# A change to a kernel

A Trainium2 kernel in Tile. Each change is traced through the code before it is run; then its result is given, and at the end why.

## The inputs

From the reference program:

~~~python
D_MODEL = 1024
BATCH = 1
SEQ = 512
DEPTH = 2
DEC_BATCH = 1
DEC_SEQ = 32
PAST_LEN = 256
CHUNK = 64
N_LEFT_CHUNKS = 8
N_BAND = N_LEFT_CHUNKS + 1
BAND_ROWS = N_LEFT_CHUNKS * CHUNK
HEAD_DIM = 64
N_HEADS_A = 8
W_A = N_HEADS_A * HEAD_DIM
REL_CLIP = 128
N_HEADS_B = 8
W_B = N_HEADS_B * HEAD_DIM
W_C = 512
N_BLOCKS_C = 8
BLOCK_C = W_C // N_BLOCKS_C
CONV_W = 4
LRU_C = 8.0
PLE_DIM = 256
N_BRANCH = 3
ROPE_BASE = 10000.0
ALPHA = (2 * DEPTH) ** 0.25
BETA = (8 * DEPTH) ** -0.25
LN_EPS = 1e-5
NEG_INF = -1e30
SPLITS = [W_A] * 4 + [W_B] * 4 + [W_C] * 2 + [D_MODEL] * 3
N_IN = sum(SPLITS)
kernel_name = 'hybrid_chunk_stream_encoder_step'
_drawn_inputs = setup_inputs
def setup_inputs(seed: int = 0) -> dict:
    key = jax.random.key(seed)
    ks = iter(jax.random.split(key, 32))
    def nrm(shape, scale):
        return jax.random.normal(next(ks), shape, jnp.float32) * scale
    rows = min(BAND_ROWS, PAST_LEN)
    a0 = jax.random.uniform(next(ks), (DEPTH, W_C), jnp.float32, 0.9, 0.999)
    sig = a0 ** (1.0 / LRU_C)
    return {
        'x_prompt': nrm((BATCH, SEQ, D_MODEL), 1.0),
        'x_sample': nrm((DEC_BATCH, DEC_SEQ, D_MODEL), 1.0),
        'p_prompt': nrm((DEPTH, BATCH, SEQ, PLE_DIM), 1.0),
        'p_sample': nrm((DEPTH, DEC_BATCH, DEC_SEQ, PLE_DIM), 1.0),
        'cache_k_a': nrm((DEPTH, DEC_BATCH, rows, N_HEADS_A, HEAD_DIM), 1.0),
        'cache_v_a': nrm((DEPTH, DEC_BATCH, rows, N_HEADS_A, HEAD_DIM), 1.0),
        'state_ret': nrm((DEPTH, DEC_BATCH, N_HEADS_B, HEAD_DIM, HEAD_DIM), 0.5),
        'state_conv': nrm((DEPTH, DEC_BATCH, CONV_W - 1, W_C), 1.0),
        'state_lru': nrm((DEPTH, DEC_BATCH, W_C), 0.5),
        'w_in': nrm((DEPTH, D_MODEL, N_IN), D_MODEL ** -0.5),
        'rel_table': nrm((DEPTH, N_HEADS_A, 2 * REL_CLIP + 1), 0.5),
        'gn_gain': 1.0 + nrm((DEPTH, W_B), 0.1),
        'conv_w': nrm((DEPTH, CONV_W, W_C), CONV_W ** -0.5),
        'conv_b': nrm((DEPTH, W_C), 0.02),
        'w_gate_a': nrm((DEPTH, N_BLOCKS_C, BLOCK_C, BLOCK_C), BLOCK_C ** -0.5),
        'b_gate_a': nrm((DEPTH, W_C), 0.02),
        'w_gate_x': nrm((DEPTH, N_BLOCKS_C, BLOCK_C, BLOCK_C), BLOCK_C ** -0.5),
        'b_gate_x': nrm((DEPTH, W_C), 0.02),
        'lru_lambda': jnp.log(sig) - jnp.log1p(-sig),
        'w_branch': nrm((DEPTH, N_BRANCH, W_A, D_MODEL), (W_A ** -0.5) * BETA),
        'w_out': nrm((DEPTH, D_MODEL, D_MODEL), (D_MODEL ** -0.5) * BETA),
        'ln_gain': 1.0 + nrm((DEPTH, D_MODEL), 0.05),
        'ln_bias': nrm((DEPTH, D_MODEL), 0.02),
        'w_ple': nrm((DEPTH, PLE_DIM, D_MODEL), PLE_DIM ** -0.5),
        'w_ple_gate': nrm((DEPTH, D_MODEL, D_MODEL), D_MODEL ** -0.5),
    }
def setup_inputs(seed=0):
    import zlib
    import numpy as np
    out = dict(_drawn_inputs(seed))
    spreads = {}
    factors = {'cache_k_a': 8.0,
     'cache_v_a': 7.447,
     'rel_table': 8.0,
     'gn_gain': 7.822,
     'b_gate_a': 8.0,
     'b_gate_x': 7.785}
    for name, (base, spread) in spreads.items():
        noise = np.random.default_rng([zlib.crc32(name.encode()), seed]).standard_normal(out[name].shape)
        drawn = base * np.exp(spread * noise) if base else spread * noise
        out[name] = jnp.asarray(drawn.astype(out[name].dtype))
    for name, factor in factors.items():
        out[name] = (out[name] * factor).astype(out[name].dtype)
    return out
~~~

## The kernel

This version passes the check below. Parts that the changes do not touch are left out, as marked.

~~~python
from contextlib import ExitStack
import numpy as np
import concourse.bass as bass
import concourse.tile as tile
from concourse import mybir
from concourse._compat import with_exitstack
F32 = mybir.dt.float32
F32R = mybir.dt.float32r
AF = mybir.ActivationFunctionType
ALU = mybir.AluOpType
MUL, ADD, SUB = ALU.mult, ALU.add, ALU.subtract
L = 2
D = 1024
NP, NS = 512, 32
N = NP + NS
H2 = N // 2
SPANS = ((0, 288), (288, N))
MM0 = 512 - SPANS[0][1]
TILES = ((0, 128), (128, 256), (256, 288), (288, 416), (416, N))
TILES_OF = ((0, 1, 2), (3, 4))
PAST = 256
HB = 64
ALPHA = float((2 * L) ** 0.25)
EPS = 1e-5
NEG = -1e30
BRANCH = {"A": 0, "B": 1, "C": 2}
COL0 = {"qa": 0, "ka": 512, "va": 1024, "za": 1536, "qb": 2048, "kb": 2560, "vb": 3072, "zb": 3584,
        "xr": 4096, "zc": 4608, "gA": 5120, "gB": 6144, "gC": 7168}
def layer_units():
    u = [[("pl", f)] for f in range(8)]
    u += [[("xr", 0), ("xr", 1)], [("wg", 0)], [("xr", 2)], [("xr", 3)]]
    u += [[("va", t)] for t in range(4)]
    for t in range(4):
        u += [[("qa", t)], [("ka", t)]]
    u += [[(k, t)] for k in ("kb", "vb", "qb") for t in range(4)]
    for br in "CAB":
        u += [[("z" + br.lower(), t)] for t in range(4)]
        for f in range(8):
            u += [[("g" + br, f)], [("b" + br, f)]]
    u += [[(k, f)] for k in ("wo", "pg") for f in range(8)]
    return u
def blocks_of(kind):
    return 2 if kind == "pl" else 4 if kind[0] == "b" else 8
UNITS = layer_units()
BLOCKS = [(kind, t, k) for g in UNITS for k in range(blocks_of(g[0][0])) for kind, t in g]
NB = len(BLOCKS)
NCH = NB // 8
AT = {k: BLOCKS.index((k, 0, 0)) for k in ("xr", "wg", "pg")}
LEAD = 8
HELD = (6, 2)
WARM = 16
PACE = {
    "turn": 2, "tk": 1, "bc0": 3, "bc1": 4, "x": 5,
    "va0": 5, "va": 3, "step": 8, "attn_end": 17, "at1": 3, "at2": 2, "at3": 3, "sample": 11, "sa1": 4, "sa2": 4,
    "sa3": 3, "lt0": 2, "lt00": 8, "lt1": 8, "lt2": 5, "lt3": 3, "lru0": 3, "lru1": 3, "lru2": 1, "lru3": 3,
    "rope1": 6, "rope2": 5, "rope3": 3, "tok": 2, "kv": 4, "mu": 2, "mu2": 2, "dec": 2, "rs": 2, "y1": 3,
    "y2": 1, "y3": 1, "gn": 8, "gn1": 2, "gn2": 6, "gn3": 2}
VEC = {"va": 0, "tok": 0, "p0": 0, "p1": 0, "pt": 0, "kv": 0, "pv": 1, "yb": 0}
C_ID, C_O64, C_O1K, C_MK = 0, 128, 256, 384
C_COS, C_SIN = 512, 512 + N
C_XQ = C_SIN + N
C_XK = C_XQ + 4 * 128
C_G128, C_G32 = C_XK + 4 * 128, C_XK + 4 * 128 + 4
NC_ = C_G32 + 4
P_CW, P_CB, P_BA, P_BX, P_LAM, P_GN, P_LG, P_LB = 0, 16, 20, 24, 28, 32, 36, 44
P_SC, P_SL = 52, 64
P_S0 = 68
NPAR = P_S0 + 256
def constants():
    c = np.zeros((128, NC_), np.float32)
    c[:, C_ID:C_ID + 128] = np.eye(128)
    c[:64, C_O64:C_O64 + 64] = 1 / 64
    c[64:, C_O64 + 64:C_O64 + 128] = 1 / 64
    c[:, C_O1K:C_O1K + 128] = 1 / 1024
    inv = (np.float32(10000.0) ** (-np.arange(32, dtype=np.float32) / np.float32(32))).astype(np.float32)
    pos = np.concatenate([np.arange(NP), PAST + np.arange(NS)]).astype(np.float32)
    ang = (pos[None, :] * inv[:, None]).astype(np.float32).astype(np.float64)
    c[:, C_COS:C_COS + N] = np.tile(np.cos(ang), (4, 1))
    c[:, C_SIN:C_SIN + N] = np.concatenate([-np.sin(ang), np.sin(ang)] * 2)
    lg = np.log1p(-np.exp2(-5.0 - np.arange(8))).astype(np.float32).astype(np.float64)
    i = np.arange(128)
    c[:, C_MK:C_MK + 128] = i[None, :] >= i[:, None]
    for h in range(8):
        rows = slice(64 * (h % 2), 64 * (h % 2) + 64)
        p = h // 2
        c[rows, C_XQ + p * 128:C_XQ + (p + 1) * 128] = np.exp(lg[h] * (i + 1.0))[None]
        c[rows, C_XK + p * 128:C_XK + (p + 1) * 128] = np.exp(-lg[h] * (i + 1.0))[None]
        c[rows, C_G128 + p] = np.exp(lg[h] * 128.0)
        c[rows, C_G32 + p] = np.exp(lg[h] * 32.0)
    return c
def bc(ap, dims):
    return bass.AP(ap.tensor, ap.offset, [ap.ap[0], *dims])
@with_exitstack
def encoder(ctx: ExitStack, tc, xT, pT, W, RB, KC, VC, PAR, CST, LGB, o_y, o_k, o_v, o_rp, o_rs, o_cv, o_lr):
    nc = tc.nc
    V, S, G, T, Q = nc.vector, nc.scalar, nc.gpsimd, nc.tensor, nc.sync
    pool = lambda name, bufs, **k: ctx.enter_context(tc.tile_pool(name=name, bufs=bufs, **k))
# ... lines 98 to 102 left out
    sm = pool("sm", 6)
    qs = pool("qs", 1)
    PS = bass.MemoryType.PSUM
    ps_mm = pool("ps_mm", 2, space=PS)
# ... lines 107 to 109 left out
    def sl(name, dt=F32, shape=(128, 4, N)):
        return slab.tile(list(shape), dt, tag="slab", name=name)
    def tmp(name, shape=(128, N)):
        return tp_.tile(list(shape), F32, tag="tmp", name=name)
    def psum(kind):
        if kind == "mm":
            return ps_mm.tile([128, 1024], F32, tag="mm", name="mm")
        return {"sc": ps_sc, "tp": ps_tp, "pv": ps_pv}[kind].tile([128, 512], F32, tag=kind, name=kind)
    cst = cp.tile([128, NC_], F32, name="cst")
    par = [cp.tile([128, NPAR], F32, name=f"par{l}") for l in range(L)]
    eps = cp.tile([128, 1], F32, name="eps")
    sp = cp.tile([128, 2, L, 4], F32, name="sp")
    zero = cp.tile([128, H2], F32R, name="zero")
    mhalf = cp.tile([128, 3], F32, name="mhalf")
    bst = cp.tile([128, L, 5, 3, 6], F32, name="bst")
    lnst = cp.tile([128, L, 2, 15], F32, name="lnst")
    warm = cp.tile([128, 1], F32, name="warm")
    o64 = cp.tile([128, 128], F32R, name="o64")
# ... lines 128 to 130 left out
    def add(job, delay=1):
        jobs.append([job, clock[0] + delay])
    def tick():
        clock[0] += 1
        stream()
        for j in list(jobs):
            while j[1] <= clock[0]:
                d = next(j[0], None)
                if d is None:
                    jobs.remove(j)
                    break
                j[1] = clock[0] + d
    def need(env, key):
        while key not in env:
            assert jobs, key
            tick()
    raw, parts, held = {}, {}, {}
    at = {"load": 0, "split": 0, "use": 0, "more": 0}
    def load(pieces=1, between=lambda: None):
        c = at["load"]
        while c in held:
            c += 1
        if c < L * NCH:
            t = wr.tile([128, 8, 128], F32, tag="raw", name="raw")
            raw[c] = t
            for k in range(0, 8, 8 // pieces):
                Q.dma_start(out=t[:, k:k + 8 // pieces, :], in_=W[c // NCH, c % NCH, :, k:k + 8 // pieces, :])
                if k == 0:
                    between()
            at["load"] = c + 1
    def split(n, h, lo):
        t = raw[n // 8][:, n % 8:n % 8 + 2]
        S.copy(h, t)
        V.tensor_tensor(lo, t, h.bitcast(F32), SUB)
        parts[n // 2] = (h, lo)
    def hold(n):
        held[n // 8] = sl("held", F32R, (128, 2, 8, 128))
        return [[held[n // 8][:, i, k:k + 2] for i in range(2)] for k in range(0, 8, 2)]
    def stream(lead=LEAD):
        while at["split"] < L * NB and at["split"] <= at["use"] + at["more"] + lead:
            n = at["split"]
            kind, f, k = BLOCKS[n % NB]
            if n // 2 not in parts:
# ... lines 174 to 177 left out
                else:
                    h = wp.tile([128, 2, 128], F32R, tag="wh", name="wh")
                    lo = wp.tile([128, 2, 128], F32R, tag="wl", name="wl")
# ... lines 181 to 184 left out
    def split_ahead(l):
        for c in range((l + 1) * NCH, (l + 1) * NCH + (AT["xr"] + 16) // 8):
            t = wr.tile([128, 8, 128], F32, tag="raw", name="raw")
            raw[c] = t
            Q.dma_start(out=t, in_=W[c // NCH, c % NCH])
            views = hold(8 * c)
            yield 8
            for i, v in enumerate(views):
                split(8 * c + 2 * i, *v)
                yield 3
    def block(ps, xh, xl, first, last, hfs=(0, 1), n=None):
        if n is None:
            n = at["use"]
            at["use"] += 1
        h, lo = parts[n // 2]
        for i, (w, x) in enumerate(((h, xh), (h, xl), (lo, xh))):
            for hf in hfs:
                a, b = SPANS[hf]
                T.matmul(ps[:, MM0 + a:MM0 + b], lhsT=w[:, n % 2, :], rhs=x[:, a:b],
                         start=first and i == 0, stop=last and i == 2)
    def copy(what, c=0):
        v = VEC[what]
        return V.tensor_copy if v == 1 or v == 2 and c % 2 else S.copy
    def hilo(h, lo, src):
        S.copy(h, src)
        V.tensor_tensor(lo, src, h.bitcast(F32), SUB)
    def busy(n):
        ps = psum("mm")
        for _ in range(n):
            T.matmul(ps[:, :H2], lhsT=zero[:, :128], rhs=zero, start=True, stop=True)
# ... lines 215 to 217 left out
    def ple_load(l):
        pr = sl("pr")
        ple_in[l] = (pr, sl("phl", F32R))
        for k in range(2):
            Q.dma_start(out=pr[:, k], in_=pT[l, :, k])
    def ple_split(l):
        pr, p2 = ple_in[l]
        for k in range(2):
            hilo(p2[:, k], p2[:, 2 + k], pr[:, k])
# ... lines 227 to 230 left out
    V.memset(lnst, 0.0)
    S.copy(warm, eps)
    load(2, lambda: ple_load(0))
    for k in range(0, 8, 2):
        if k < 6:
# ... lines 236 to 256 left out
    def layer(l, env, nxt):
        pa = par[l]
        def pcol(c, t):
            return pa[:, c + t:c + t + 1]
        def flip(dst, src, c0, rows, eng):
            tp = psum("tp")
            for t in range(4):
                T.transpose(tp[:rows, t * 128:(t + 1) * 128], src[:, t, c0:c0 + rows], ident)
            eng(dst, tp[:rows])
        def tok_steps(src, tok, toks, d):
            for c in range(5):
                flip(tok[:, c] if c < 4 else toks, src, c * 128, 128 if c < 4 else NS, copy("va" if src is env["VA"] else "tok", c))
                yield d
        def bias_loads(p):
            for j in range(2):
                b = tmp("bias", (128, 512))
                Q.dma_start(out=b, in_=RB[l, 2 * p + j])
                env["bias", p, j] = b
        def va_job():
            tok, toks = sl("vatok", shape=(128, 4, 512)), tmp("vatoks", (NS, 512))
            yield from tok_steps(env["VA"], tok, toks, PACE["va"])
            env["vatok"], env["vatoks"] = tok, toks
        def exps(x, sc, b):
            s = sm.tile([128, 4], F32, tag="sst", name="sst")
            V.tensor_tensor_reduce(out=x, in0=sc, in1=b, scale=-1.0, scalar=3e38, op0=ADD, op1=ALU.min,
                                   accum_out=s[:, 0:1])
            S.activation(x, x, AF.Exp, bias=s[:, 0:1], scale=-1.0, accum_out=s[:, 1:2])
            return x, s
        def norm(x, s):
            V.reciprocal(s[:, 2:3], s[:, 1:2])
            V.tensor_scalar(x, x, s[:, 2:3], None, MUL)
        def attn_job():
            while not all(k in env for k in ("vatok", "gates", ("K", 0))):
                yield 2
            env["ya"] = sl("ya")
            bias_loads(0)
            yield 4
            for p in range(4):
                while ("K", p) not in env:
                    yield 2
                for j in range(2):
                    G.memset(env["bias", p, j][0:64, 448:512], NEG)
                for qs in ((0, 1), (2,), (3,)):
                    if qs[0] == 2 and p < 3:
                        bias_loads(p + 1)
                    add(attn_step(p, qs))
                    yield PACE["step"]
            yield PACE["attn_end"]
            env["ya1"] = True
        def attn_step(p, qs):
            QTh, QTl, KTh, KTl = (env[k] for k in ("QTh", "QTl", "KTh", "KTl"))
            scs, xs, todo = [psum("sc") for _ in range(2)], [], []
            o = 0
            now = [], []
            for j in range(2):
                xs.append(tmp("sx", (128, 512)))
            for i in qs:
                n = (i + 1) * 128
                for k, (q_, k_) in enumerate(((QTh, KTh), (QTl, KTh), (QTh, KTl))):
                    for j in range(2):
                        r = slice(64 * j, 64 * j + 64)
                        T.matmul(scs[j][:, o:o + n], lhsT=q_[r, p, i * 128:i * 128 + 128], rhs=k_[r, p, :n],
                                 start=k == 0, stop=k == 2)
                for j in range(2):
                    now[j].append((xs[j][:, o:o + n], scs[j][:, o:o + n], env["bias", p, j][:, 512 - n:]))
                o += n
            for j in range(2):
                for a in todo:
                    norm(*a)
                todo = [exps(*a) for a in now[j]]
                yield PACE["at1"]
            for a in todo:
                norm(*a)
            yield PACE["at2"]
            for j in range(2):
                tp = psum("tp")
                for c in range(0, o, 128):
                    T.transpose(tp[:, c:c + 128], xs[j][:, c:c + 128], ident)
                copy("p%d" % j)(xs[j][:, :o], tp[:, :o])
                yield PACE["at3"]
            if qs[0] == 0:
                env["pv"] = psum("pv")
            pv = env["pv"]
            o = 0
            for i in qs:
                for kt in range(i + 1):
                    for j in range(2):
                        h = 2 * p + j
                        T.matmul(pv[64 * j:64 * j + 64, i * 128:i * 128 + 128],
                                 lhsT=env["vatok"][:, kt, h * 64:h * 64 + 64], rhs=xs[j][:, o:o + 128],
                                 start=kt == 0, stop=kt == i)
                    o += 128
            if qs[-1] == 3:
                copy("pv")(env["ya"][:, p, :NP], pv)
        def sample_loads():
            t = sl("kvc", shape=(128, 4 * N))
            ks = t[:, :4 * (PAST + NS)].rearrange("p (a b) -> p a b", a=4)
            vc = t[:, 4 * (PAST + NS):].rearrange("p (a b) -> p a b", a=2)
            Q.dma_start(out=ks[:, :, :PAST], in_=KC[l])
            Q.dma_start(out=vc, in_=VC[l])
            V.tensor_copy(ks[:, :, PAST:], env["kn"])
            return ks, vc
        def sample_job():
            ks, vc = sample_loads()
            sb = [tmp("sb", (128, PAST + NS)) for _ in range(2)]
            for h in range(8):
                Q.dma_start(out=sb[h % 2][32 * (h // 2):32 * (h // 2) + 32],
                            in_=RB[l, h, 0:NS, 128:128 + PAST + NS])
            while "ya" not in env:
                yield 2
            yield PACE["sample"]
            xs = []
            for j in range(2):
                r = slice(64 * j, 64 * j + 64)
                sc = psum("sc")
                for p in range(4):
                    T.matmul(sc[32 * p:32 * p + 32, :PAST + NS], lhsT=env["qs"][r, p], rhs=ks[r, p],
                             tile_position=(64 * j, 32 * p))
                xs.append(exps(tmp("sx", (128, PAST + NS)), sc[:, :PAST + NS], sb[j]))
                yield PACE["sa1"]
            for x in xs:
                norm(*x)
            yield PACE["sa2"]
            pts = []
            for j in range(2):
                x = xs[j][0]
                tp = psum("tp")
                for kt in range(3):
                    rows = 128 if kt < 2 else NS
                    T.transpose(tp[:rows, kt * 128:(kt + 1) * 128], x[:, kt * 128:kt * 128 + rows], ident)
                x = tmp("PT", (128, 384))
                copy("pt")(x[:, :256], tp[:, :256])
                copy("pt")(x[:NS, 256:], tp[:NS, 256:384])
                pts.append(x)
                yield PACE["sa3"]
            pv = psum("sc")
            for p in range(4):
                for kt in range(3):
                    rows = 128 if kt < 2 else NS
                    for j in range(2):
                        h = 2 * p + j
                        hs = slice(h * 64, h * 64 + 64)
                        T.matmul(pv[64 * j:64 * j + 64, p * 32:p * 32 + 32],
                                 lhsT=vc[:, kt, hs] if kt < 2 else env["vatoks"][:, hs],
                                 rhs=pts[j][:rows, kt * 128 + p * 32:kt * 128 + p * 32 + 32],
                                 start=kt == 0, stop=kt == 2, tile_position=(0, 64 * j))
            V.tensor_copy(env["ya"][:, :, NP:], pv[:, :128].rearrange("p (a b) -> p a b", a=4))
            env["ya2"] = True
        W547 = NP + 3 + NS
        def lru_tile(t):
            if t == 0:
                env["lru"] = [sl("lru_r"), sl("lru_i"), sl("lru_a")]
            R, I, _ = env["lru"]
# ... lines 410 to 415 left out
            xch, xcl = (tp_.tile([128, W547], F32R, tag="tmp", name="xch") for _ in range(2))
            hilo(xch, xcl, xc)
            yield PACE["lt2"]
            for g in range(2):
                w, lo = ([parts[(l * NB + AT["wg"] + g * 4 + t) // 2][i][:, t % 2] for i in range(2)])
                ps = psum("sc"), psum("pv")
                for i, (wg, x) in enumerate(((w, xch), (w, xcl), (lo, xch))):
                    for p_, c0 in ((ps[0], 0), (ps[1], W547 - 274)):
# ... lines 424 to 435 left out
        def lru_job():
            R, I, A = env["lru"]
# ... lines 438 to 456 left out
            yield 2
            env["yc"] = y
            Q.dma_start(out=o_lr[l, :, :, 0:1], in_=y[:, :, NP - 1:NP])
            Q.dma_start(out=o_lr[l, :, :, 1:2], in_=y[:, :, N - 1:N])
        def rope_tile(key, t, x):
            a = env[key][:, t]
            sw = tmp("swap")
            for b in range(0, 128, 64):
                Q.dma_start(out=sw[b:b + 32], in_=a[b + 32:b + 64])
                Q.dma_start(out=sw[b + 32:b + 64], in_=a[b:b + 32])
            yield PACE["rope1"]
            V.tensor_tensor(a, a, cst[:, C_COS:C_COS + N], MUL)
            G.tensor_tensor(sw, sw, cst[:, C_SIN:C_SIN + N], MUL)
            yield PACE["rope2"]
            V.tensor_tensor(a, a, sw, ADD)
            w = cst[:, x + t * 128:x + (t + 1) * 128]
            e = a[:, :NP].rearrange("p (c i) -> p c i", c=4)
            G.tensor_tensor(e, e, bc(w, [[0, 4], [1, 128]]), MUL)
            G.tensor_tensor(a[:, NP:], a[:, NP:], w[:, :NS], MUL)
            yield PACE["rope3"]
            env[key, t] = True
        def ret_job():
            e3 = lambda ap: ap.rearrange("p (h e) -> p h e", e=64)
            while ("KB", 3) not in env or "ya1" not in env or "ya2" not in env:
                yield 2
            KB = env["KB"]
            vt, vts = sl("vbtok", shape=(128, 4, 512)), tmp("vbtoks", (NS, 512))
            yield from tok_steps(env["VB"], vt, vts, PACE["tok"])
            kt, kts = sl("kbtok", shape=(128, 4, 512)), tmp("kbtoks", (NS, 512))
            yield from tok_steps(KB, kt, kts, PACE["tok"])
            kv = sl("kv", shape=(128, 16, 64))
            std = sl("states", shape=(128, 16, 128))
            G.memset(std, 0.0)
            kvs = tmp("kvs", (128, 4, 64))
            for c in range(5):
                ps = psum("sc")
                for p in range(4):
                    for j in range(2):
                        hs = slice((2 * p + j) * 64, (2 * p + j) * 64 + 64)
                        T.matmul(ps[64 * j:64 * j + 64, p * 64:p * 64 + 64],
                                 lhsT=kt[:, c, hs] if c < 4 else kts[:, hs],
                                 rhs=vt[:, c, hs] if c < 4 else vts[:, hs], tile_position=(0, 64 * j))
                copy("kv")(kv[:, 4 * c:4 * c + 4] if c < 4 else kvs, ps[:, :256].rearrange("p (a b) -> p a b", a=4))
                yield PACE["kv"]
            mu = sm.tile([128, 64], F32, tag="mu", name="mu", bufs=1)
            vh = vt.rearrange("p c (h e) -> p (c h) e", e=64)
            for c in range(4):
                V.tensor_reduce(mu[:, 8 * c:8 * c + 8], vh[:, 8 * c:8 * c + 8], mybir.AxisListType.X, ADD)
                yield PACE["mu"]
            V.tensor_reduce(mu[:NS, 32:40], e3(vts), mybir.AxisListType.X, ADD)
            V.tensor_scalar(mu[:, :32], mu[:, :32], 1.0 / 64, None, MUL)
            V.tensor_scalar(mu[:NS, 32:40], mu[:NS, 32:40], 1.0 / 64, None, MUL)
            for c in range(4):
                e = vh[:, 8 * c:8 * c + 8]
                G.tensor_tensor(e, e, bc(mu[:, 8 * c:8 * c + 8], [[1, 8], [0, 64]]), SUB)
                yield PACE["mu2"]
            G.tensor_tensor(e3(vts), e3(vts), bc(mu[:NS, 32:40], [[1, 8], [0, 64]]), SUB)
            yield 2
            g128 = bc(cst[:, C_G128:C_G128 + 4], [[1, 4], [0, 64]])
            s0 = e3(pa[:, P_S0:P_S0 + 256])
            for c in range(4):
                e = kv[:, 4 * c:4 * c + 4]
                if c:
                    V.tensor_tensor(e, e, kv[:, 4 * c - 4:4 * c], ADD)
                V.tensor_tensor(e, e, g128, MUL)
                yield PACE["dec"]
            V.tensor_tensor(kvs, kvs, s0, ADD)
            V.tensor_tensor(kvs, kvs, bc(cst[:, C_G32:C_G32 + 4], [[1, 4], [0, 64]]), MUL)
            yield 3
            Q.dma_start(out=o_rp[l], in_=kv[:, 12:16])
            Q.dma_start(out=o_rs[l], in_=kvs)
            smu = mu[:, 40:56]
            V.tensor_reduce(smu[:, :12], kv[:, :12], mybir.AxisListType.X, ADD)
            V.tensor_reduce(smu[:, 12:], s0, mybir.AxisListType.X, ADD)
            V.tensor_scalar(smu, smu, 1.0 / 64, None, MUL)
            yield 3
            for j in range(2):
                r = slice(64 * j, 64 * j + 64)
                V.tensor_tensor(std[r, :12, 64 * j:64 * j + 64], kv[r, :12], bc(smu[r, :12], [[1, 12], [0, 64]]), SUB)
                V.tensor_tensor(std[r, 12:, 64 * j:64 * j + 64], s0[r], bc(smu[r, 12:], [[1, 4], [0, 64]]), SUB)
            yield 6
            while ("QB", 3) not in env or "ya1" not in env:
                yield 2
            QB = env["QB"]
            mask = cst[:, C_MK:C_MK + 128]
            ins = tmp("ins", (NS, 2, 4, 32))
            for j in range(2):
                r = slice(64 * j, 64 * j + 64)
                sc = psum("sc")
                for p in range(4):
                    T.matmul(sc[:NS, p * 32:p * 32 + 32], lhsT=KB[r, p, NP:], rhs=QB[r, p, NP:],
                             tile_position=(64 * j, 0))
                V.tensor_tensor(ins[:, j], sc[:NS, :128].rearrange("p (a b) -> p a b", a=4),
                                bc(mask[:NS, :NS], [[0, 4], [1, 32]]), MUL)
            yield 2
            for p in range(4):
                inn, scs = [], [psum("sc") for _ in range(2)]
                for c in range(4):
                    cc = slice(c * 128, c * 128 + 128)
                    for j in range(2):
                        r = slice(64 * j, 64 * j + 64)
                        T.matmul(scs[j][:, cc], lhsT=KB[r, p, cc], rhs=QB[r, p, cc])
                for sc in scs:
                    x = tmp("inner", (128, 512))
                    V.tensor_tensor(x.rearrange("p (c i) -> p c i", c=4), sc.rearrange("p (c i) -> p c i", c=4),
                                    bc(mask, [[0, 4], [1, 128]]), MUL)
                    inn.append(x)
                    yield PACE["y1"]
                yield PACE["y2"]
                pv = psum("pv")
                for c in range(4):
                    cc = slice(c * 128, c * 128 + 128)
                    for j in range(2):
                        h = 2 * p + j
                        T.matmul(pv[64 * j:64 * j + 64, cc], lhsT=vt[:, c, h * 64:h * 64 + 64], rhs=inn[j][:, cc],
                                 start=c == 0, stop=False)
                for c in range(1, 4):
                    cc = slice(c * 128, c * 128 + 128)
                    T.matmul(pv[:, cc], lhsT=std[:, (c - 1) * 4 + p], rhs=QB[:, p, cc], start=False, stop=c == 3)
                copy("yb")(QB[:, p, :NP], pv)
                yield PACE["y3"]
            pv = psum("pv")
            for q in range(4):
                for j in range(2):
                    h = 2 * q + j
                    T.matmul(pv[64 * j:64 * j + 64, q * 32:q * 32 + 32], lhsT=vts[:, h * 64:h * 64 + 64],
                             rhs=ins[:, j, q], start=q == 0, stop=False, tile_position=(0, 64 * j))
            for q in range(4):
                T.matmul(pv[:, q * 32:q * 32 + 32], lhsT=std[:, 12 + q], rhs=QB[:, q, NP:], start=False, stop=q == 3)
            S.copy(QB[:, :, NP:], pv[:, :128].rearrange("p (a b) -> p a b", a=4))
            yield 2
            env["yb_"] = QB
            for t in range(4):
                add(group_norm(t), 1 + PACE["gn"] * t)
        def group_norm(t):
            y = env["yb_"][:, t]
            sq = tmp("sq")
            S.activation(sq, y, AF.Square)
            yield PACE["gn1"]
            h, lo = (tp_.tile([128, N], F32R, tag="tmp", name="sqh") for _ in range(2))
            hilo(h, lo, sq)
            yield PACE["gn2"]
            ps = psum("sc"), psum("sc")
            for hf in range(2):
                for i, x in enumerate((h, lo)):
                    T.matmul(ps[hf][:, :H2], lhsT=o64, rhs=x[:, hf * H2:(hf + 1) * H2], start=i == 0, stop=i == 1)
            for hf in range(2):
                S.activation(sq[:, hf * H2:(hf + 1) * H2], ps[hf][:, :H2], AF.Sqrt, bias=eps)
            for c in range(0, N, 136):
                yield PACE["gn3"]
                V.reciprocal(sq[:, c:c + 136], sq[:, c:c + 136])
            yield 1
            G.tensor_tensor(y, y, sq, MUL)
# ... lines 610 to 613 left out
        def span(hf):
            return slice(0, N) if hf is None else slice(*SPANS[hf])
        last = l == L - 1
        def rt(f, hf):
            return env["r", f // 4][:, f % 4, span(hf)]
        bs = bst[:, l]
        def turn(ps, c, f0, f1):
            a, b = TILES[c]
            for f in range(f0, f1):
                T.transpose(ps[:b - a, f % 4 * 128:f % 4 * 128 + 128], env["r", f // 4][:, f % 4, a:b], ident)
        def stats(ps, c, i, f0, f1):
            n = TILES[c][1] - TILES[c][0]
            V.bn_stats(bs[:n, c, i], ps[:n, f0 % 4 * 128:(f1 - 1) % 4 * 128 + 128])
        def stats_job(hf, q):
            for c in range(5) if hf is None else TILES_OF[hf]:
                n = TILES[c][1] - TILES[c][0]
                ps = psum("sc")
                turn(ps, c, 4 * q, 4 * q + 4)
                stats(ps, c, q, 4 * q, 4 * q + 4)
                if last:
                    env["tk", c, q] = tmp("tk", (128, 512))
                    S.copy(env["tk", c, q][:n], ps[:n])
                yield PACE["tk"]
            if q:
                add(ln_job(hf), 0)
        def stats_end(t):
            for c in TILES_OF[1]:
                if t == 6:
                    env["tk", c, 1] = psum("tp" if c == 3 else "pv")
                ps = env["tk", c, 1]
                turn(ps, c, *((4, 7) if t == 6 else (7, 8)))
                stats(ps, c, 1 + t % 6, *((4, 7) if t == 6 else (7, 8)))
                yield 0
            if t == 7:
                add(ln_job(1), 0)
        def ln_job(hf):
            tiles = TILES_OF[hf]
            end = last and hf
            np_ = len(tiles)
            w = lnst[:, l, hf]
            mv, e, A, B = w[:, :2 * np_].rearrange("p (a b) -> p a b", b=2), w[:, 6:6 + np_], w[:, 9:9 + np_], w[:, 12:12 + np_]
# ... lines 655 to 659 left out
            if last:
                yield from tok_ln(hf, tiles, mv, A, B)
                return
            V.scalar_tensor_tensor(B, mv[:, :, 0], -1.0, A, MUL, MUL)
            yield PACE[f"bc{hf}"]
            AB = []
            first = SPANS[hf][0]
            for q, src in enumerate((B, A)):
                ps = psum("sc" if hf else "tp" if q else "pv")
                for i, c in enumerate(tiles):
                    a, b = TILES[c]
                    T.matmul(ps[:, a - first:b - first], lhsT=bc(src[:b - a, i:i + 1], [[0, 128]]),
                             rhs=ident[:b - a, :b - a])
                AB.append(ps[:, :SPANS[hf][1] - first])
            A = tmp("lnA")[:, span(hf)]
            V.tensor_copy(A, AB[1])
            yield 1
            while hf and ("x", 7, 0) not in nxt:
                yield 1
            for f in range(2, 8):
# ... lines 680 to 693 left out
        def tok_ln(hf, tiles, mv, A, B):
            work = [(q, i, c) for q in range(2) for i, c in enumerate(tiles)]
            gain, bias = (env["gb"][:, k * 1024:k * 1024 + 1024].rearrange("p (a b) -> p a b", a=2) for k in range(2))
            xs = {}
            for q, i, c in work:
                n = TILES[c][1] - TILES[c][0]
                x = env["tk", c, q][:n]
                y = xs[q, i] = tmp("ty", (128, 512))[:n] if hf and q else x
                V.scalar_tensor_tensor(y, x, mv[:n, i, 0:1], gain[:n, q], SUB, MUL)
                if not hf:
                    yield 1
            for q, i, c in work:
                a, b = TILES[c]
                n = b - a
                y = xs[q, i]
                V.scalar_tensor_tensor(y, y, A[:n, i:i + 1], bias[:n, q], MUL, ADD)
                Q.dma_start(out=o_y[a:b, 512 * q:512 * q + 512], in_=y)
                if not hf:
                    yield 1
        KEY = {"ka": "KT", "va": "VA", "qb": "QB", "kb": "KB", "vb": "VB"}
        def evac(kind, t, ps, hf=None):
            pv = ps[:, MM0:MM0 + N]
            if kind in KEY:
# ... lines 717 to 722 left out
                else:
                    S.copy(d, pv)
                if kind == "ka":
                    if t == 0:
# ... lines 727 to 732 left out
                    if t == 3:
                        add(sample_job())
                if t == 3 and kind in ("ka", "va"):
                    Q.dma_start(out=(o_k if kind == "ka" else o_v)[l], in_=env[key])
                if kind == "va" and t == 3:
                    add(va_job(), PACE["va0"])
                if kind in ("qb", "kb"):
                    add(rope_tile(key, t, C_XQ if kind == "qb" else C_XK))
                if kind == "vb" and t == 3:
                    add(ret_job())
            elif kind == "qa":
                if t == 0:
                    env["QTh"], env["QTl"] = sl("QTh", F32R), sl("QTl", F32R)
                    env["qs"], env["kn"] = (qs.tile([128, 4, NS], F32, name=k) for k in ("qs", "kn"))
                h = env["QTh"][:, t]
                S.mul(h, pv, 0.125)
                V.scalar_tensor_tensor(env["QTl"][:, t], pv, 0.125, h.bitcast(F32), MUL, SUB)
                S.mul(env["qs"][:, t], pv[:, NP:], 0.125)
            elif kind == "xr":
                if t == 0:
# ... lines 753 to 755 left out
                xrp = env["xrp"]
                S.copy(xrp[:, t, 3:3 + NP], pv[:, :NP])
                S.copy(xrp[:, t, NP + 6:], pv[:, NP:])
                if t == 3:
                    Q.dma_start(out=o_cv[l, :, :, 0:3], in_=xrp[:, :, NP:NP + 3])
# ... lines 761 to 796 left out
            elif kind == "pl":
                if t % 4 == 0:
                    env["ple", t // 4] = sl("ple")
                S.copy(env["ple", t // 4][:, t % 4], pv)
            elif kind == "wo":
                a, b = t // 4, t % 4
# ... lines 803 to 814 left out
        def gate(t, ps, hf):
            r = rt(t, hf)
            sg = tmp("sg")[:, span(hf)]
            S.activation(sg, ps[:, MM0:MM0 + N][:, span(hf)], AF.Sigmoid)
            yield 1
            V.tensor_tensor(sg, sg, env["ple", t // 4][:, t % 4, span(hf)], MUL)
            V.tensor_tensor(r, r, sg, ADD)
            if t == 3 or t == 7 and not (last and hf):
                yield PACE["turn"]
                add(stats_job(hf, t // 4), 0)
            elif t in (6, 7) and last and hf:
                add(stats_end(t), 2 * (t == 6))
        def by_halves(units, together):
            first, m = at["use"], len(units)
            pss = [psum("mm") for _ in units] if together else [None] * m
            order = [(u, k) for k in range(8) for u in range(m)] if together else \
                    [(u, k) for u in range(m) for k in range(8)]
            for hf in range(2):
                for i, (u, k) in enumerate(order):
# ... lines 834 to 837 left out
                    if not together and k == 0:
                        pss[u] = psum("mm")
                    block(pss[u], st["xh"][k // 4][:, k % 4], st["xl"][k // 4][:, k % 4], k == 0, k == 7, (hf,),
                          first + i if hf else None)
# ... lines 842 to 847 left out
        for group in UNITS:
# ... lines 849 to 864 left out
            if kind == "pg" and t == HELD[l]:
                by_halves([("pg", f) for f in range(t, 8)], False)
                break
            if l and kind == "xr" and t == 0:
                by_halves(group, True)
                continue
            pss = [psum("mm") for _ in group]
            for k in range(nk):
                for ps in pss:
# ... lines 874 to 880 left out
                    else:
                        need(env, ("x", k, 1))
                        if len(group) > 1:
                            at["more"] += 0.5
                        xh, xl = st["xh"][a][:, b], st["xl"][a][:, b]
# ... lines 886 to 889 left out
    def x_job(env):
        for k in range(8):
            a, b = k // 4, k % 4
            hilo(st["xh"][a][:, b], st["xl"][a][:, b], x0[a][:, b])
            env["x", k, 0] = env["x", k, 1] = True
            yield 2
        Q.dma_start(out=cst, in_=CST)
        yield 2
        yield from decay_rates()
        S.copy(o64, cst[:, C_O64:C_O64 + 128])
    with tc.manual_schedule():
        envs = [{} for _ in range(L + 1)]
# ... lines 902 to 904 left out
        for l in range(L):
            layer(l, envs[l], envs[l + 1])
        while jobs:
            tick()
def kernel(**inputs):
# ... lines 910 to 913 left out
    def feat(a, t):
        a = np.moveaxis(a, -1, 0)
        return np.moveaxis(a.reshape(t, 128, *a.shape[1:]), 0, 1)
    xT = feat(np.concatenate([g["x_prompt"][0], g["x_sample"][0]]), 8)
    pT = np.stack([feat(np.concatenate([g["p_prompt"][l, 0], g["p_sample"][l, 0]]), 2) for l in range(L)])
    W = np.empty((L, NCH, 128, 8, 128), f32)
    for l in range(L):
        for n, (kind, t, k) in enumerate(BLOCKS):
            if kind == "wg":
                W[l, n // 8, :, n % 8] = 0
                for b in range(2):
                    r = slice(64 * b, 64 * b + 64)
                    W[l, n // 8, r, n % 8, r] = g["w_gate_x" if k // 4 else "w_gate_a"][l, 2 * (k % 4) + b]
                continue
# ... lines 928 to 935 left out
    RB = np.ascontiguousarray(g["rel_table"][:, :, idx])
    KC = np.stack([feat(g["cache_k_a"][l, 0].reshape(PAST, 512), 4) for l in range(L)])
    VC = np.stack([g["cache_v_a"][l, 0].reshape(2, 128, 512).transpose(1, 0, 2) for l in range(L)])
    PAR = np.empty((L, 128, NPAR), f32)
    for l in range(L):
        put = lambda c, a: PAR[l, :, c:c + a[0].size].__setitem__(slice(None), a.reshape(128, -1))
        for j in range(4):
            put(P_CW + 4 * j, feat(g["conv_w"][l, j], 4))
# ... lines 944 to 951 left out
    outs = {"o_y": (N, D), "o_k": (L, 128, 4, N), "o_v": (L, 128, 4, N), "o_rp": (L, 128, 4, 64),
            "o_rs": (L, 128, 4, 64), "o_cv": (L, 128, 4, 6), "o_lr": (L, 128, 4, 2)}
    nc = bacc.Bacc("TRN2", target_bir_lowering=False, num_devices=1)
    args = []
    for k in ins:
        ins[k] = np.ascontiguousarray(ins[k])
        args.append(nc.dram_tensor(f"in_{k}", ins[k].shape, F32, kind="ExternalInput").ap())
    for k, shape in outs.items():
        args.append(nc.dram_tensor(k, shape, F32, kind="ExternalOutput").ap())
# ... lines 961 to 963 left out
    def tok(a):
        return a.transpose(2, 1, 0).reshape(a.shape[2], -1)
    def both(a, n):
        return [np.stack([tok(a[l][:, :, s]).reshape(1, -1, *n) for l in range(L)])
                for s in (slice(0, a.shape[3] * NP // N), slice(a.shape[3] * NP // N, None))]
    y = r["o_y"]
    kp, ks = both(r["o_k"], (8, 64))
    vp, vs = both(r["o_v"], (8, 64))
    ret = [np.stack([r[k][l].transpose(1, 0, 2).reshape(1, 8, 64, 64) for l in range(L)]) for k in ("o_rp", "o_rs")]
    cv = [np.stack([tok(r["o_cv"][l][:, :, s])[None] for l in range(L)]) for s in (slice(0, 3), slice(3, 6))]
    lr = [np.stack([tok(r["o_lr"][l][:, :, s:s + 1]) for l in range(L)]) for s in (0, 1)]
    return (y[None, :NP], y[None, NP:], kp, vp, ks, vs, ret[0], ret[1], cv[0], cv[1], lr[0], lr[1])
~~~

## The check

Each version is built for the chip and then run in the instruction-level simulator with its race detector on. The run must end, and the outputs must be finite and agree with the reference within bounds. A version can fail by a data race, a semaphore race, a deadlock, NaN or inf, wrong values, a read of memory that it has not written, or a refusal by the build. The simulator fills memory that was never written with NaN and refuses most reads of bytes that still belong to an earlier tile. Tile gives a tile its slot at its first write; tiles of one tag take their slots in the order in which the code first writes them, while other ready work may be reordered; a deadlock over slots is found when the kernel is built.

## Change 1, to the kernel above

~~~diff
--- before.py
+++ after.py
@@ -51,7 +51,7 @@
 WARM = 16
 PACE = {
     "turn": 2, "tk": 1, "bc0": 3, "bc1": 4, "x": 5,
-    "va0": 5, "va": 3, "step": 8, "attn_end": 17, "at1": 3, "at2": 2, "at3": 3, "sample": 11, "sa1": 4, "sa2": 4,
+    "va0": 5, "va": 3, "step": 8, "attn_end": 6, "at1": 3, "at2": 2, "at3": 3, "sample": 11, "sa1": 4, "sa2": 4,
     "sa3": 3, "lt0": 2, "lt00": 8, "lt1": 8, "lt2": 5, "lt3": 3, "lru0": 3, "lru1": 3, "lru2": 1, "lru3": 3,
     "rope1": 6, "rope2": 5, "rope3": 3, "tok": 2, "kv": 4, "mu": 2, "mu2": 2, "dec": 2, "rs": 2, "y1": 3,
     "y2": 1, "y3": 1, "gn": 8, "gn1": 2, "gn2": 6, "gn3": 2}
@@ -289,6 +289,7 @@
             while not all(k in env for k in ("vatok", "gates", ("K", 0))):
                 yield 2
             env["ya"] = sl("ya")
+            env["pvs"] = []
             bias_loads(0)
             yield 4
             for p in range(4):
@@ -302,9 +303,14 @@
                     add(attn_step(p, qs))
                     yield PACE["step"]
             yield PACE["attn_end"]
+            flush()
             env["ya1"] = True
+        def flush():
+            while env["pvs"]:
+                env["pvs"].pop(0)()
         def attn_step(p, qs):
             QTh, QTl, KTh, KTl = (env[k] for k in ("QTh", "QTl", "KTh", "KTl"))
+            flush()
             scs, xs, todo = [psum("sc") for _ in range(2)], [], []
             o = 0
             now = [], []
@@ -334,6 +340,8 @@
                     T.transpose(tp[:, c:c + 128], xs[j][:, c:c + 128], ident)
                 copy("p%d" % j)(xs[j][:, :o], tp[:, :o])
                 yield PACE["at3"]
+            env["pvs"].append(lambda: attn_pv(p, qs, xs))
+        def attn_pv(p, qs, xs):
             if qs[0] == 0:
                 env["pv"] = psum("pv")
             pv = env["pv"]
@@ -488,16 +496,19 @@
             std = sl("states", shape=(128, 16, 128))
             G.memset(std, 0.0)
             kvs = tmp("kvs", (128, 4, 64))
-            for c in range(5):
+            for cs in ((0, 1), (2, 3), (4,)):
                 ps = psum("sc")
-                for p in range(4):
-                    for j in range(2):
-                        hs = slice((2 * p + j) * 64, (2 * p + j) * 64 + 64)
-                        T.matmul(ps[64 * j:64 * j + 64, p * 64:p * 64 + 64],
-                                 lhsT=kt[:, c, hs] if c < 4 else kts[:, hs],
-                                 rhs=vt[:, c, hs] if c < 4 else vts[:, hs], tile_position=(0, 64 * j))
-                copy("kv")(kv[:, 4 * c:4 * c + 4] if c < 4 else kvs, ps[:, :256].rearrange("p (a b) -> p a b", a=4))
-                yield PACE["kv"]
+                for c in cs:
+                    for p in range(4):
+                        for j in range(2):
+                            hs = slice((2 * p + j) * 64, (2 * p + j) * 64 + 64)
+                            o = c % 2 * 256 + p * 64
+                            T.matmul(ps[64 * j:64 * j + 64, o:o + 64], lhsT=kt[:, c, hs] if c < 4 else kts[:, hs],
+                                     rhs=vt[:, c, hs] if c < 4 else vts[:, hs], tile_position=(0, 64 * j))
+                m = 4 * len(cs)
+                copy("kv")(kv[:, 4 * cs[0]:4 * cs[0] + m] if c < 4 else kvs,
+                           ps[:, :64 * m].rearrange("p (a b) -> p a b", a=m))
+                yield PACE["kv"] * len(cs)
             mu = sm.tile([128, 64], F32, tag="mu", name="mu", bufs=1)
             vh = vt.rearrange("p c (h e) -> p (c h) e", e=64)
             for c in range(4):
@@ -549,13 +560,17 @@
                 V.tensor_tensor(ins[:, j], sc[:NS, :128].rearrange("p (a b) -> p a b", a=4),
                                 bc(mask[:NS, :NS], [[0, 4], [1, 32]]), MUL)
             yield 2
-            for p in range(4):
-                inn, scs = [], [psum("sc") for _ in range(2)]
+            def scores(p):
+                scs = [psum("sc") for _ in range(2)]
                 for c in range(4):
                     cc = slice(c * 128, c * 128 + 128)
                     for j in range(2):
                         r = slice(64 * j, 64 * j + 64)
                         T.matmul(scs[j][:, cc], lhsT=KB[r, p, cc], rhs=QB[r, p, cc])
+                return scs
+            scs = scores(0)
+            for p in range(4):
+                inn = []
                 for sc in scs:
                     x = tmp("inner", (128, 512))
                     V.tensor_tensor(x.rearrange("p (c i) -> p c i", c=4), sc.rearrange("p (c i) -> p c i", c=4),
@@ -564,15 +579,17 @@
                     yield PACE["y1"]
                 yield PACE["y2"]
                 pv = psum("pv")
+                for c in range(1, 4):
+                    cc = slice(c * 128, c * 128 + 128)
+                    T.matmul(pv[:, cc], lhsT=std[:, (c - 1) * 4 + p], rhs=QB[:, p, cc], start=c == 1, stop=False)
                 for c in range(4):
                     cc = slice(c * 128, c * 128 + 128)
                     for j in range(2):
                         h = 2 * p + j
                         T.matmul(pv[64 * j:64 * j + 64, cc], lhsT=vt[:, c, h * 64:h * 64 + 64], rhs=inn[j][:, cc],
-                                 start=c == 0, stop=False)
-                for c in range(1, 4):
-                    cc = slice(c * 128, c * 128 + 128)
-                    T.matmul(pv[:, cc], lhsT=std[:, (c - 1) * 4 + p], rhs=QB[:, p, cc], start=False, stop=c == 3)
+                                 start=False, stop=c == 3)
+                if p < 3:
+                    scs = scores(p + 1)
                 copy("yb")(QB[:, p, :NP], pv)
                 yield PACE["y3"]
             pv = psum("pv")
~~~

### Trace

**1. The diff in order.**
- `PACE["attn_end"]`: 17 becomes 6. This is the number of ticks before `env["ya1"]`.
- `attn_job`: creates `env["pvs"] = []` and calls `flush()` after `attn_end`.
- `flush`: new; pops and runs the closures. It is also called at the head of `attn_step`.
- `attn_step`: its PV tail becomes `attn_pv(p, qs, xs)`, appended as a closure. It touches PSUM tag "pv", `xs` (tag "tmp") and `env["ya"]`.
- `ret_job` KV products: pairs (0,1), (2,3), (4,) share one "sc" bank, columns `c % 2 * 256 + p * 64`.
- `ret_job` scores: `scores(p)` allocates two "sc" tiles, and the next p is issued before the `QB[:, p]` copy.
- `ret_job` "pv" group: the `std` matmuls come first with `start=c == 1`; the `vt` matmuls finish with `stop=c == 3`.

**2. KV pairs.** For cs=(0,1): c=0 writes columns 0..255, c=1 writes 256..511. `m=8`, so the copy reads 512 columns into `kv[:, 0:8]`, 8x64 values. For (2,3), c is left at 3, and the destination is `kv[:, 8:16]`. For (4,), c=4, `4 % 2 * 256 = 0`, `m=4`, and the destination is `kvs` (128,4,64). Each column block gets one complete matmul per half. A later start clears bits in the bank but leaves data, as the Trainium skill states for `first_mm`, and no block accumulates. Shapes and values hold.

**3. The "pv" group reordered.** The c=1 matmul has M=128 and start=True, so the bits of the whole bank in all four quadrants are cleared, and columns 128..255 are written. c=2 and c=3 come with clear bits and overwrite. Then `vt` c=0 with start=False meets clear bits in columns 0..127 and overwrites; c=1..3 add onto the `std` products. The j=0 matmuls set bits in quadrants 0 and 1, j=1 in quadrants 2 and 3, so neither spoils the other. Is chunk 0 missing a term? It never had a state term in prefill. The sum is the same.

**4. Score prefetch.** `scores(p + 1)` reads `KB[r, p+1]` and `QB[r, p+1, cc]`. The following copy writes `QB[:, p, :NP]`, a different p. For p=0 the scores come from `scores(0)`; for p=3 `if p < 3` stops it. The two old "sc" tiles have been read by both `V.tensor_tensor` calls before the new ones are written, and those reads depend on no later matmul. The bodies wanting `scs` see the rebinding within the same generator. Sound.

**5. Closure contents.** `lambda: attn_pv(p, qs, xs)` captures parameters and a local of its own `attn_step` call, so each generator keeps its own values. `xs` is not rebound. `flush` and `attn_pv` are local to `layer`, defined before any job runs. Names resolve.

**6. Timing of a middle step.** `add(job)` sets the start to clock+1, and each yield of d resumes at clock+d. Let a step be added at tick T. It starts at T+1. The `at1` yields give T+4 and T+7; `at2` gives T+9; the two `at3` yields give T+12 and T+15. The append follows the j loop, so it happens at T+15. The next step starts at T+9 and finds this closure absent. The one after starts at T+17 and flushes it. Order of p is kept: (p,(3,)) is run at the start of (p+1,(2,)), before (p+1,(0,1)) is run. `env["pv"]` is therefore replaced in order.

**7. Timing of the last step.** Is the last closure ever popped? For p=3, qs=(3,), `attn_job` calls `add(attn_step(p, qs))` at T0, then yields 8 and resumes at T0+8. Both loops end; `yield PACE["attn_end"]` with 6 resumes at T0+14. There `flush()` runs. The preceding step, qs=(2,), was added at T0-8 and appended at T0+7, so it is popped. The last step appends at T0+15, one tick later.

**8. Checking that count.** Could the append come at T0+14? A job added inside `tick` is not in `list(jobs)` of that pass, and its time is clock+1 anyway: start T0+1. Sum: 1+3+3+2+3+3 = 15. The other side: 8+6 = 14. Ticks increase the clock by one, and both jobs measure from the same clock, so stalls in `need` or `stream` shift neither against the other. The order in the jobs list is irrelevant, since the ticks differ. The count holds in both layers.

**9. Another caller of flush?** Its calls are the one in `attn_job` after `attn_end` and the one at the start of each `attn_step`. No further step is created after p=3, qs=(3,). The next layer has its own `env`, hence its own list. Unchanged hidden lines cannot call a function that did not exist before. The closure remains in the list for ever. The old `attn_end` of 17 would have put the flush at T0+25.

**10. What is lost.** The missing call has `qs[-1] == 3`, the only one that performs `copy("pv")(env["ya"][:, p, :NP], pv)` for p=3. So `ya[:, 3, 0:512]` is not written. `sample_job` writes only `env["ya"][:, :, NP:]`, columns 512..543. p=0..2 are written by their own closures. The PV matmuls for query tile 3 of heads 6 and 7 are also absent.

**11. Who reads it?** `env["ya1"]` is set at T0+14, so anything waiting on it proceeds. Branch A multiplies this attention result by its gate and feeds the "bA" blocks; the exact lines in `evac` are left out, but the reference output needs these 128 features for all 512 prompt tokens. `ya` is a "slab" tile, and that tag rotates among many tiles such as `pr`, `phl`, `xrp` and `lru_r`. The number of buffers is left out. If the slot is reused, the bytes belong to an earlier tile; if fresh, they were never written.

**12. Slot pressure.** `xs` tiles live about two ticks longer, until the flush. The "tmp" count is left out, so no deadlock can be shown from it. The lost closure creates no waiting instruction, so it causes no hang itself.

**13. Weighing.** The retention rewrites close. The one-tick miss between T0+14 and T0+15 is certain in the build order and hits layer 0 first. The forecast is that the simulator objects when branch A reads `ya[:, 3, :NP]`, unwritten under that tile: a read of stale or unwritten memory. NaN in an output is the less likely name for the same fault.

Verdict before the run: it reads memory that it has not written, or goes out of bounds (chance of passing: 3 in 100).

### Result

The version read memory that it had not written, or went out of bounds.

~~~text
RuntimeError: Attempt to read data for sbuf tensor ya_1307 (id: 183) accessed memory that's potentially conflicting with
  - lru_r_514 (line 111, id: 82)
~~~

## Trying a fix

Steps 7 to 10 name this fault. The tile read, ya_1307 (id 183), lacks its p=3 prompt columns. Those bytes still belong to lru_r_514 (id 82), whose "line 111" is likely the slab.tile call. The flush must follow the append, so "attn_end" needs 8.

~~~diff
--- before.py
+++ after.py
@@ -52,5 +52,5 @@
 PACE = {
     "turn": 2, "tk": 1, "bc0": 3, "bc1": 4, "x": 5,
-    "va0": 5, "va": 3, "step": 8, "attn_end": 6, "at1": 3, "at2": 2, "at3": 3, "sample": 11, "sa1": 4, "sa2": 4,
+    "va0": 5, "va": 3, "step": 8, "attn_end": 8, "at1": 3, "at2": 2, "at3": 3, "sample": 11, "sa1": 4, "sa2": 4,
     "sa3": 3, "lt0": 2, "lt00": 8, "lt1": 8, "lt2": 5, "lt3": 3, "lru0": 3, "lru1": 3, "lru2": 1, "lru3": 3,
     "rope1": 6, "rope2": 5, "rope3": 3, "tok": 2, "kv": 4, "mu": 2, "mu2": 2, "dec": 2, "rs": 2, "y1": 3,
~~~

The last closure is appended at T0+15 and flushed at T0+16, before ya1. A value of 7 would tie, and attn_job, earlier in jobs, would flush first. Now the p=3 copy is issued in both layers. The new risk is slot order: xs and vatok gain a last reader just before retention starts, and the rewritten retention arithmetic has not yet been judged by a completed run. Both look sound. Chance of passing: 88 in 100.

The patched version passed the check.

The pass confirms that a last flush at T0+16, after the append at T0+15, supplies the missing `ya` columns; the patched version was not run on a chip. It cures the fault and adds no order beyond that. It gives up two ticks of the earlier `env["ya1"]`, leaving it nine ticks sooner than before the change. No run tested the retention rewrites alone, and the flush still depends on hand-counted yields in `PACE`. That `line 111` is likely the slab call rests on no left-out line: counted from `# ... lines 107 to 109 left out`, line 111 is the printed `return slab.tile(...)`.

## Why change 1 failed

A flush runs only what is already in the list; this follows from `while env["pvs"]` in `flush`. Before the change, the PV code stood inline at the end of `attn_step`, so its copy was issued at T0+15 whoever else ran, and `env["ya1"]` followed at T0+25.

A chip would be harmed too (not run). The instructions are missing from the program, so branch A would take bytes that an earlier tile left for heads 6 and 7.

The trace in hindsight. The forecast was right, for the right cause. Steps 6 to 8 decided it, and their sums recount correctly. Step 7 also holds for the preceding closure, appended at T0+7 and popped at T0+14.

Step 11 rested on left-out lines for the reader and the slab count. The message settles its doubt between a fresh slot and a reused one: the slot was reused. The retention rewrites of steps 2 to 4 and the longer-lived `xs` tiles of step 12 are in the patched version as well, which built and ran. No second fault was named.

To carry over. When work is moved into closures that a timed job flushes, sum the yields of the last producer up to its append and of the flusher up to its final call. Check that the final flush comes later, since no later step will collect what it misses.
